# A change to a kernel

A Trainium2 kernel in raw Bass. Each change is traced through the code before it is run; then its result is given, and at the end why.

## The inputs

From the reference program:

~~~python
D_MODEL = 1024
BATCH = 1
SEQ = 512
DEPTH = 1
CTX_LEN = 256
GRID_W = 64
D_MIX = D_MODEL
D_ATTN = D_MIX // 2
D_CONV = D_MIX - D_ATTN
HEAD_DIM = 64
N_Q_HEADS = D_ATTN // HEAD_DIM
N_KV_HEADS = 2
GROUP = N_Q_HEADS // N_KV_HEADS
ROPE_AXIS_DIM = HEAD_DIM // 2
ROPE_THETA = 10000.0
Q_BLOCK = 128
CONV_WIDTH = 31
CONV_PAD = (CONV_WIDTH - 1) // 2
EPS = 1e-6
Q_LO, Q_HI = 0, D_ATTN
K_LO, K_HI = Q_HI, Q_HI + N_KV_HEADS * HEAD_DIM
V_LO, V_HI = K_HI, K_HI + N_KV_HEADS * HEAD_DIM
ZA_LO, ZA_HI = V_HI, V_HI + D_ATTN
GLU_LO, GLU_HI = ZA_HI, ZA_HI + 2 * D_CONV
ZC_LO, ZC_HI = GLU_HI, GLU_HI + D_CONV
D_IN = ZC_HI
N_MIXERS = 2
MIX_WIDTH = 3 * D_MODEL // 4
MEM_WIDTH = D_MODEL - MIX_WIDTH
MEM_HEADS = 4
MEM_HEAD_DIM = MEM_WIDTH // MEM_HEADS
MEM_TOKENS = 256
RWKV_HEADS = MIX_WIDTH // HEAD_DIM
DECAY_LORA = 64
ICLR_LORA = 64
GATE_LORA = 128
RWKV_COLS = 3 * MIX_WIDTH + DECAY_LORA + ICLR_LORA + GATE_LORA
RWKV_IN = RWKV_COLS + MEM_WIDTH
D_FF = 4 * D_MODEL
def setup_inputs(seed=0):
    out = dict(first_inputs(seed))
    for name, value in second_inputs(seed + 1).items():
        if name != "x":
            out[name + "_2"] = value
    return out
def setup_inputs(seed=0):
    import zlib
    import numpy as np
    out = dict(_drawn_inputs(seed))
    spreads = {}
    factors = {'ctx': 3.117,
     'b_mod': 2.964,
     'q_norm_w': 8.0,
     'k_norm_w': 8.0,
     'conv_b': 7.034,
     'conv_ln_w': 3.613,
     'conv_ln_b': 8.0,
     'b_pw': 5.864,
     'mem_norm_g_2': 8.0,
     'mem_q_norm_g_2': 8.0,
     'mem_k_norm_g_2': 8.0,
     'rw_w2_2': 4.837,
     'rw_a0_2': 3.578,
     'rw_k_k_2': 11.239,
     'rw_lnx_g_2': 11.696,
     'rw_lnx_b_2': 55.264,
     'norm_ffn_g_2': 3.637,
     'rw_r_k_2': 3.107}
    for name, (base, spread) in spreads.items():
        noise = np.random.default_rng([zlib.crc32(name.encode()), seed]).standard_normal(out[name].shape)
        drawn = base * np.exp(spread * noise) if base else spread * noise
        out[name] = jnp.asarray(drawn.astype(out[name].dtype))
    for name, factor in factors.items():
        out[name] = (out[name] * factor).astype(out[name].dtype)
    return out
~~~

## The kernel

This version passes the check below. Parts that the changes do not touch are left out, as marked.

~~~python
from contextlib import ExitStack
import numpy as np
import concourse.bass as bass
from concourse import mybir
F32 = mybir.dt.float32
F32R = mybir.dt.float32r
ALU = mybir.AluOpType
ACT = mybir.ActivationFunctionType
AX = mybir.AxisListType.X
P = 128
D = 1024
DK = D // P
S = 512
# ... lines 14 to 23 left out
NP = 6
# ... lines 25 to 28 left out
LEVELS = (2, 4, 8, 16, 32)
# ... lines 30 to 40 left out
RING = 6
# ... lines 42 to 45 left out
MU_CHAIN = 2 * len(LEVELS)
# ... lines 47 to 68 left out
TAB = [("cos", S), ("sin", S), ("reset", S), ("rot", P), ("heads", P), ("ones", P), ("ident", P),
       ("before", P), ("upto", P), ("m1", P)] + [(f"m{b}", P) for b in LEVELS]
# ... lines 71 to 76 left out
BLOCKS = (["kmem0", "kmem1"]
# ... lines 78 to 82 left out
          + ["wdad", "gd"] + [f"{x}_{p}" for p in range(NP) for x in "krv"] + ["qm0", "qm1"]
# ... lines 84 to 87 left out
BLOCK_AT = {n: i for i, n in enumerate(BLOCKS)}
IN_BLOCKS = BLOCKS[BLOCK_AT["a0"]:BLOCK_AT["gate0"]]
PAIR_BLOCKS = BLOCKS[BLOCK_AT["wdad"]:BLOCK_AT["mix0"]]
SPLIT = IN_BLOCKS + BLOCKS[BLOCK_AT["out0"]:]
SPLIT_AT = {n: i for i, n in enumerate(SPLIT)}
SLOT = [b % RING for b in range(BLOCK_AT["wdad"])]
SLOT += [n % 2 for n in range(len(PAIR_BLOCKS))]
SLOT += [(SLOT[-1] + 1 + n) % RING for n in range(len(BLOCKS) - len(SLOT))]
USES = [SLOT[:b + 1].count(SLOT[b]) for b in range(len(BLOCKS))]
BEFORE = [max((a for a in range(b) if SLOT[a] == SLOT[b]), default=None) for b in range(len(BLOCKS))]
# ... lines 98 to 104 left out
def beside_level(p, b):
    last = {LEVELS[0]: ["gm"], LEVELS[1]: ["gv"], LEVELS[3]: ["gg"]}.get(b, []) if p else []
    following = {LEVELS[1]: ["v"], LEVELS[3]: ["bon"]}.get(b, []) if p + 1 < NP else []
    return [f"{x}_{p - 1}" for x in last] + [f"{x}_{p + 1}" for x in following]
QZ_BLOCKS = [f"q{j}" for j in range(NQ)] + [f"zc{i}" for i in range(CK)] + [f"za{j}" for j in range(NQ)]
def psum_order():
# ... lines 111 to 138 left out
    add(*(f"out{m}" for m in range(DK)), "h1_sum", "wdad", "gd")
# ... lines 140 to 148 left out
    for p in range(NP):
# ... lines 150 to 154 left out
        for n, b in enumerate(LEVELS):
# ... lines 156 to 158 left out
            add(*(f"{'xn' if b != LEVELS[-1] else 'xf'}{b}_{p}_{g}" for g in range(NG)))
# ... lines 160 to 188 left out
    last, count, at, plan = [None] * 8, [0] * 8, 0, {}
# ... lines 190 to 192 left out
        before = []
# ... lines 194 to 199 left out
        at = here + n
# ... lines 201 to 207 left out
def build(nc, small, tables, xT, ctxT, memT, weights, saved, outT):
    plan = psum_plan()
    with ExitStack() as ctx:
# ... lines 211 to 223 left out
        ring = sb("ring", P, RING, D)
# ... lines 225 to 258 left out
        at = 16 * S
# ... lines 260 to 271 left out
        at = 0
# ... lines 273 to 292 left out
        WH = [over("in_weights_high", "work", 0, P, 2, D)]
        WL = [over("in_weights_low", "work", DK * S, P, 2, D)]
        WH.append(over("out_weights_high", "work", 0, P, 2, D))
        WL.append(over("out_weights_low", "work", 16 * S, P, 2, D))
        WH.append(over("pair_weights_high", "ring", 2 * D, P, 2, D))
        WL.append(over("pair_weights_low", "ring", 4 * D, P, 2, D))
        WH.append(over("weights_high", "work", 2 * FH_TILES * S, P, 2, D))
        WL.append(over("weights_low", "work", 2 * FH_TILES * S + 2 * D, P, 2, D))
# ... lines 301 to 349 left out
        k_blocks, r_ready, key_step, gn_done = map(sem, ("k_blocks_ready", "r_blocks_ready", "key_step", "gn_done"))
        x_first = sem("inverse_started")
        gn_sq, gn_rs = sem("gn_squares"), sem("gn_rstd")
        w_high, w_low, half_used = map(sem, ("weights_high_ready", "weights_low_ready", "first_down_block_used"))
# ... lines 354 to 360 left out
            b, n, _, _ = plan[name]
            return psum[rows, b * S:b * S + (w or n * S)]
        def bank4(name):
            return bank(name).rearrange("p (g t) -> p g t", g=G)
        def is_full(name):
            return full[plan[name][0]], plan[name][2]
        def is_free(name):
            return free[plan[name][0]], plan[name][2]
        def group(q):
            return sum(q >= SPLIT_AT[n] for n in ("out0", "wdad", "mix0"))
        def split_used(q):
            name = SPLIT[q]
            if not name.startswith("down"):
                return is_full({"k": "kx", "v": "vx"}.get(name, name))
            product, b = name.rsplit("_", 1)
            if int(b) == DOWN_BLOCKS - 1:
                return is_full(product)
            firsts = [n for n in SPLIT if n.startswith("down") and not n.endswith(f"_{DOWN_BLOCKS - 1}")]
            return half_used, firsts.index(name) + 1
        def full_inc(ins, name):
            ins.then_inc(full[plan[name][0]], 1)
        def free_inc(ins, name):
            ins.then_inc(free[plan[name][0]], 1)
        sigmoids = ([(f"g{i}", True, is_free(f"a{i}")) for i in range(CK)]
                    + [(f"zc{i}", False, is_free(f"zc{i}")) for i in range(CK)]
                    + [(f"za{j}", False, is_free(f"za{j}")) for j in range(NQ)]
                    + [(f"conv{i}", False, (conv_act, i + 1)) for i in range(CK)]
                    + [("wd", False, (low_used, 1)), ("gd_sig", False, None)]
                    + [(f"{x}_{p}", True, None) for p in range(NP) for x in "wA"])
        sig_at, kept = {}, 0
        for n, (name, frees, _) in enumerate(sigmoids):
            kept += not frees
            sig_at[name] = (n, is_free(name) if frees else (sig_exp, kept))
        heads = ([("kmem0", is_free("kmem0")), ("kmem1", is_free("kmem1")), ("kx", (k_ready, 1)),
                  ("kc", is_free("kc"))] + [(f"q{j}", (q_ready, j + 1)) for j in range(NQ)]
                 + [("qm0", is_free("qm0")), ("qm1", is_free("qm1"))])
        head_at = {name: n for n, (name, _) in enumerate(heads)}
        block = ctx.enter_context(nc.Block())
        @block.sync
        def _(sp):
            sp.dma_start(MEM, memT).then_inc(mem_in, 16)
            sp.dma_start(TB[:, 3 * S:], tables[:, 3 * S:]).then_inc(tables_in, 16)
            sp.dma_start(SV[:], small).then_inc(small_in, 16)
            sp.dma_start(CTX, ctxT).then_inc(ctx_in, 16)
            mod_seen = 0
            for b, name in enumerate(BLOCKS):
                if b == BLOCK_AT["shift4"]:
                    sp.dma_start(X[:], xT).then_inc(x_in, 16)
                if b == BLOCK_AT["scale4"]:
                    sp.dma_start(TB[:, 0:3 * S], tables[:, 0:3 * S]).then_inc(token_tables_in, 16)
                if b == BLOCK_AT["k_0"]:
                    for m in range(DK):
                        sp.wait_ge(*is_free(f"out{m}"))
                        sp.dma_start(saved[:, m, :], X[:, m, :]).then_inc(x_saved, 16)
                if b == BLOCK_AT["mix0"]:
                    sp.wait_ge(*is_full("qm1"))
                    sp.wait_ge(x_saved, 16 * DK)
                    sp.dma_start(X[:], saved).then_inc(x_in, 16)
                if BEFORE[b] is not None:
                    before = last_product(BLOCKS[BEFORE[b]])
                    if before in SPLIT_AT and BLOCKS[BEFORE[b]] not in ("k", "v"):
                        sp.wait_ge(w_low, SPLIT_AT[before] + 1)
                    elif before is None:
                        mod_seen += 1
                        sp.wait_ge(mod_block_used, mod_seen)
                    else:
                        sp.wait_ge(*is_full(before))
                sp.dma_start(ring[:, SLOT[b], :], weights[b]).then_inc(slot[SLOT[b]], 16)
            for m in range(DK):
                sp.wait_ge(*is_free(f"down{HALVES - 1}_{m}"))
                sp.dma_start(outT[:, m, :], X[:, m, :]).then_inc(out_stored, 16)
            sp.wait_ge(out_stored, 16 * DK)
        @block.gpsimd
        def _(pool):
            pool.memset(GLU, 0.0).then_inc(zeroed, 1)
            pool.wait_ge(*is_free(f"out{DK - 1}"))
            pool.memset(TZ, 0.0).then_inc(zeroed, 1)
            pool.wait_ge(*is_full("h1_sum"))
            for z in (ABD, BBD, KBD, RBD[0], VBD, H[0][:, 0, :]):
                pool.memset(z, 0.0).then_inc(zeroed, 1)
# ... lines 441 to 447 stand in the diff
                    pool.wait_ge(*is_full(f"mrk_{p - 1}_{NG - 1}"))
                for rows, cs in ((slice(0, DH), slice(0, DH)), (slice(DH, P), slice(DH, P))):
# ... lines 450 to 455 stand in the diff
            pool.wait_ge(v_ready, NP)
            pool.wait_ge(*is_free(f"bon_{NP - 1}"))
            pool.memset(QMZ, 0.0).then_inc(zeroed, 1)
        @block.tensor
        def _(pe):
            order = iter(psum_order())
            def take(name, w=None, rows=slice(0, P)):
                assert next(order)[0] == name, name
                for before in plan[name][3]:
                    pe.wait_ge(*is_free(before))
                return bank(name, w, rows)
            def loaded(name):
                b = BLOCK_AT[name]
                pe.wait_ge(slot[SLOT[b]], 16 * USES[b])
                return ring[:, SLOT[b], :]
            def sum_over(name, src, n, w, each=None):
                out = take(name, w)
                for k in range(n):
                    if each:
                        pe.wait_ge(each[0], each[1] + k)
                    last = pe.matmul(out, tab("ones"), src(k), start=k == 0, stop=k == n - 1)
                full_inc(last, name)
            def project(block_name, name, src, w=S, each=None):
                wt = loaded(block_name)
                out = take(name, w)
                for k in range(DK):
                    if each:
                        pe.wait_ge(each[0], each[1] + k)
                    last = pe.matmul(out, wt[:, k * P:(k + 1) * P], src(k), start=k == 0, stop=k == DK - 1)
                full_inc(last, name)
            def split_product(block_name, out, high, low, order=range(DK), first=True, last=True, each=None):
                q = SPLIT_AT[block_name]
                pe.wait_ge(w_high, q + 1)
                pe.wait_ge(w_low, q + 1)
                for n, k in enumerate(order):
                    if each:
                        each(n, k)
                    wh, wl = (w[group(q)][:, q % 2, k * P:(k + 1) * P] for w in (WH, WL))
                    pe.matmul(out, wh, high(k), start=first and n == 0, stop=False)
                    pe.matmul(out, wh, low(k), start=False, stop=False)
                    ins = pe.matmul(out, wl, high(k), start=False, stop=last and n == len(order) - 1)
                return ins
            def in_product(block_name, name, each=None):
                full_inc(split_product(block_name, take(name), lambda k: UH[:, k, :], lambda k: UL[:, k, :],
                                       each=each), name)
            def one(name, stationary, moving, w=S):
                full_inc(pe.matmul(take(name, w), stationary, moving, start=True, stop=True), name)
            def head_sums(n, w=S):
                pe.wait_ge(head_sq, n + 1)
                one(f"hs{n}", tab("heads"), HS[:, n % 2, 0:w], w)
            def rotate(n, name):
                pe.wait_ge(*is_free(name))
                one(f"rot{n}", tab("rot"), QW[:])
            def modulation(g):
                lo, hi = take(f"{g}_lo", rows=slice(0, 2)), take(f"{g}_hi", rows=slice(0, 2))
                for k in range(DK):
                    wt = loaded(f"{g}{k}")
                    a = pe.matmul(lo, SILU_C[:, k, :], wt[:, 0:S], start=k == 0, stop=k == DK - 1)
                    b = pe.matmul(hi, SILU_C[:, k, :], wt[:, S:D], start=k == 0, stop=k == DK - 1)
                    if k < DK - 1:
                        b.then_inc(mod_block_used, 1)
                full_inc(a, f"{g}_lo")
                full_inc(b, f"{g}_hi")
            def modulation_turn(g, rows):
                pe.wait_ge(*is_free(f"{g}_lo"))
                pe.wait_ge(*is_free(f"{g}_hi"))
                out = take(f"{g}_t", 2 * DK)
                for k in range(DK):
                    last = pe.transpose(out[:, 2 * k:2 * k + 2], rows[0:2, k * P:(k + 1) * P],
                                        tab("ident")[0:2, 0:2])
                full_inc(last, f"{g}_t")
            pe.wait_ge(tables_in, 16)
            pe.wait_ge(squares, 1)
            sum_over("mem_sum", lambda k: SQ[:, k, 0:SM], DK, SM)
            pe.wait_ge(squares, 2)
            sum_over("ctx_sum", lambda k: SQ[:, k, SM:SM + SC], DK, SC)
            pe.wait_ge(normed, 1)
            for i in range(2):
                project(f"kmem{i}", f"kmem{i}", lambda k: MEM[:, k, :], SM)
            head_sums(0, SM)
# ... lines 536 to 659 left out
            for x in ("wdad", "gd"):
                full_inc(split_product(x, take(x), lambda k: UHX[:, k, :], lambda k: UL[:, k, :],
                                       each=pair_tile if x == "wdad" else None), x)
# ... lines 663 to 725 left out
            project_part("k_0", 0, DK)
            low_rank(0)
            project_part("r_0", 0, DK)
            project_part("v_0", 0, DK)
# ... lines 730 to 732 left out
            project_part("k_1", 0, DK)
            project_part("r_1", 0, DK)
            kk_sum(1)
            for p in range(NP):
                pe.wait_ge(bd_ready, p + 1)
                pe.wait_ge(k_blocks, p + 1)
# ... lines 739 to 751 left out
                for b in LEVELS:
# ... lines 753 to 759 left out
                    if p and b == LEVELS[0]:
                        gn_mean(p - 1)
                    if p and b == LEVELS[1]:
                        gn_square(p - 1)
                    if p and b == LEVELS[3]:
                        gate_low_rank(p - 1)
                    if p + 1 < NP and b == LEVELS[1]:
                        project_part(f"v_{p + 1}", 0, DK // 2)
                    if p + 1 < NP and b == LEVELS[3]:
                        bonus_sum(p + 1)
                    if p == NP - 1:
                        memory_unit(2 * LEVELS.index(b))
                    for g in range(NG):
                        pe.wait_ge(*is_free(f"xp{b}_{p}_{g}"))
                        pe.wait_ge(*is_free(f"xt{b}_{p}_{g}"))
                        if b != LEVELS[-1]:
# ... lines 776 to 778 left out
                        if p + 1 < NP and b == LEVELS[1] and g == 0:
                            project_part(f"v_{p + 1}", DK // 2, DK)
                    if p == NP - 1:
                        memory_unit(2 * LEVELS.index(b) + 1)
# ... lines 783 to 787 left out
                for g in range(NG):
                    pe.wait_ge(*is_free(f"xf{LEVELS[-1]}_{p}_{g}"))
# ... lines 790 to 863 left out
        def _(act):
# ... lines 865 to 933 left out
            def weights_high(q):
                first = q < 2 or group(q) != group(q - 2)
                if not first:
                    act.wait_ge(*split_used(q - 2))
                elif group(q) == 0:
                    act.wait_ge(*is_full("x_sum"))
                elif group(q) == 1:
                    act.wait_ge(*is_full("cvar"))
                elif group(q) == 2:
                    act.wait_ge(w_low, SPLIT_AT["out7"] + 1)
                else:
                    act.wait_ge(*is_full(f"y_{NP - 1}_{NG - 1}"))
                b = BLOCK_AT[SPLIT[q]]
                act.wait_ge(slot[SLOT[b]], 16 * USES[b])
                act.activation(WH[group(q)][:, q % 2, :], ring[:, SLOT[b], :], ACT.Copy).then_inc(w_high, 1)
# ... lines 949 to 954 left out
            for n, x in enumerate(IN_BLOCKS):
# ... lines 956 to 971 left out
                if n > SPLIT_AT["q0"] and n <= SPLIT_AT["q0"] + NQ:
# ... lines 973 to 1009 left out
            weights_high(SPLIT_AT["out0"])
            weights_high(SPLIT_AT["out0"] + 1)
# ... lines 1012 to 1014 left out
            for m in range(DK):
                if m + 2 < DK:
                    weights_high(SPLIT_AT["out0"] + m + 2)
                act.wait_ge(*is_free(f"out{m}"))
                act.activation(SQ1[:, m, :], X[:, m, :], ACT.Square).then_inc(res_squares, 1)
            weights_high(SPLIT_AT["wdad"])
            weights_high(SPLIT_AT["gd"])
# ... lines 1022 to 1026 left out
            def shift_start(name, n, out):
                act.wait_ge(*is_full(name))
                act.activation(out, bank(name), ACT.Copy, scale=MU1[:, n:n + 1]).then_inc(partial, 1)
                if group(SPLIT_AT[name] + 2) == 2:
                    weights_high(SPLIT_AT[name] + 2)
            act.wait_ge(consts_ready, 1)
            shift_start("wdad", MU_WDAD, T1)
            shift_start("gd", MU_GD, T2)
            act.wait_ge(*is_free("wdad"))
            sigmoid("wd", T1[0:DH, :], scale=-2.0, rows=slice(0, DH))
            act.wait_ge(*is_free("gd"))
# ... lines 1038 to 1046 left out
            def pair_inputs(p):
# ... lines 1048 to 1062 left out
                shift_start(f"r_{p}", MU_PAIR + 3 * p + 1, R0)
# ... lines 1064 to 1067 left out
            def pair_values(p):
                if p:
                    act.wait_ge(v_ready, p)
                shift_start(f"v_{p}", MU_PAIR + 3 * p + 2, V0)
            def value_blocks(p):
                act.wait_ge(*is_free(f"v_{p}"))
# ... lines 1074 to 1089 left out
            for p in range(NP):
# ... lines 1091 to 1093 left out
                for b in LEVELS:
                    for g in range(NG):
                        copy_out(f"xt{b}_{p}_{g}", XT[g])
                    if p == NP - 1:
                        memory_unit(2 * LEVELS.index(b))
                        memory_unit(2 * LEVELS.index(b) + 1)
                    if p and b == LEVELS[0]:
                        gn_squares(p - 1)
                    if p and b == LEVELS[1]:
                        gn_rstd(p - 1)
                    if p + 1 < NP and b == LEVELS[1]:
                        pair_values(p + 1)
                    if p + 1 < NP and b == LEVELS[2]:
# ... lines 1107 to 1123 left out
            weights_high(SPLIT_AT["mix0"])
# ... lines 1125 to 1133 left out
            for q in range(SPLIT_AT["mix0"], len(SPLIT)):
# ... lines 1135 to 1156 left out
        def _(vec):
# ... lines 1158 to 1220 left out
            def weights_low(q):
                b = BLOCK_AT[SPLIT[q]]
                vec.wait_ge(w_high, q + 1)
                vec.tensor_tensor(WL[group(q)][:, q % 2, :], ring[:, SLOT[b], :],
                                  WH[group(q)][:, q % 2, :].bitcast(F32), ALU.subtract).then_inc(w_low, 1)
            def normed_low(n, k):
                vec.wait_ge(u_high, n * DK + k + 1)
                vec.tensor_tensor(UL[:, k, :], U[:, k, :], (UH, UHX, UH)[n][:, k, :].bitcast(F32), ALU.subtract).then_inc(u_low, 1)
            for k in range(DK + 1):
# ... lines 1230 to 1234 left out
                if k == DK // 2 + 1:
                    vec.wait_ge(*is_full("vmem"))
                    weights_low(0)
            weights_low(1)
# ... lines 1239 to 1282 left out
            for n, x in enumerate(IN_BLOCKS):
                if n + 2 < len(IN_BLOCKS):
                    weights_low(n + 2)
# ... lines 1286 to 1294 left out
                if n > SPLIT_AT["q0"] and n <= SPLIT_AT["q0"] + NQ:
# ... lines 1296 to 1307 left out
                    more -= hi - lo
            convolve(2, taps - 2 * TAPS, TAPS)
            def row_max(i, name, w):
                vec.wait_ge(*is_full(name))
                one = slice(i % 4, i % 4 + 1)
                link(vec.tensor_reduce(ROWMAX[:, one], bank(name, w), AX, ALU.max))
                vec.tensor_scalar(NEGMAX[:, one], ROWMAX[:, one], -DH ** -0.5, None, ALU.mult).then_inc(negmax, 1)
            def divide(i, name, probs):
                vec.wait_ge(*is_free(name))
                one = slice(i % 4, i % 4 + 1)
                link(vec.reciprocal(ROWINV[:, one], ROWSUM[:, one]))
                vec.tensor_scalar(probs, probs, ROWINV[:, one], None, ALU.mult).then_inc(probs_scaled, 1)
            def divide_pair(u):
                for h in range(2):
                    vec.wait_ge(*is_free(f"s{u}_{h}"))
                i = 2 * u % 4
                link(vec.reciprocal(ROWINV[:, i:i + 2], ROWSUM[:, i:i + 2]))
                for h in range(2):
                    probs = PR[(2 * u + h) % PROBS]
                    vec.tensor_scalar(probs, probs, ROWINV[:, i + h:i + h + 1], None,
                                      ALU.mult).then_inc(probs_scaled, 1)
            def gated_heads(j):
                vec.wait_ge(*is_full(f"o{j}"))
                free_inc(vec.tensor_tensor(CAT[:, j, :], bank(f"o{j}"), ZA[:, j, :], ALU.mult), f"o{j}")
            vec.wait_ge(*is_free("za3"))
            for u in range(STEPS + VALUE_LAG):
                if u >= QT + VALUE_LAG and (u - VALUE_LAG) % QT == 0:
                    gated_heads((u - VALUE_LAG) // QT - 1)
                if 15 <= u < 15 + CK:
                    n = u - 15
                    vec.wait_ge(*is_full(f"pw{n}"))
                    free_inc(scaled_product(CAT[:, NQ + n, :], bank(f"pw{n}"), col("b_pw", n), ZC[:, n, :], ALU.add),
                             f"pw{n}")
                if u == 7:
                    vec.wait_ge(*is_full("cmean"))
                    for n in range(CK):
                        ins = scaled_sum(CV[:, n, :], bank("cmean"), -1.0 / (CK * P), CV[:, n, :])
                    free_inc(ins, "cmean")
                if u < STEPS:
                    for h in range(2):
                        row_max(2 * u + h, f"s{u}_{h}", SKEYS)
                if 1 <= u <= STEPS:
                    divide_pair(u - 1)
                if CONV_STEP * u < TAPS:
                    convolve(3, CONV_STEP * u, min(CONV_STEP * (u + 1), TAPS))
                if u == 2:
                    modulation_columns("gate", 2, "b_gate")
                if u in (9, 10):
                    vec.wait_ge(conv_rs, 1)
                    for n in (2 * u - 18, 2 * u - 17):
                        link(scaled_product(CV[:, n, :], CV[:, n, :], col("ln_w", n), RS[:, 1, :]))
                        vec.tensor_scalar(CV[:, n, :], CV[:, n, :], col("ln_b", n), None, ALU.add).then_inc(conv_ln, 1)
                if u in (10, 12):
                    for n in (u - 10, u - 9):
                        denominator(f"conv{n}")
                if u in (11, 13):
                    for n in (u - 11, u - 10):
                        s = sigmoid_of(f"conv{n}")
                        vec.tensor_tensor(CV[:, n, :], CV[:, n, :], s, ALU.mult).then_inc(conv_act, 1)
            gated_heads(NQ - 1)
            vec.wait_ge(conv_out, CK)
            weights_low(SPLIT_AT["out0"])
            for n, k in enumerate(OUT_ORDER):
                vec.wait_ge(out_high, n + 1)
                vec.tensor_tensor(OUTL[:, k, :], CAT[:, k, :], OUTH[:, k, :].bitcast(F32), ALU.subtract
                                  ).then_inc(out_low, 1)
            weights_low(SPLIT_AT["out0"] + 1)
            vec.wait_ge(*is_free("gate_t"))
            for m in range(DK):
                if m + 2 < DK:
                    weights_low(SPLIT_AT["out0"] + m + 2)
                vec.wait_ge(*is_full(f"out{m}"))
                free_inc(scaled_sum(X[:, m, :], bank(f"out{m}"), MOD[:, 2, m, 0:1], X[:, m, :]), f"out{m}")
                if m > 1:
                    add_squares(SQ1, m - 1, (res_squares, m))
            add_squares(SQ1, DK - 1, (res_squares, DK))
            def normalise(n, row, gain, behind=None):
                vec.wait_ge(rstd, n)
                for k in range(DK + 1):
                    if k < DK:
# ... lines 1388 to 1406 stand in the diff
            denominator("gd_sig")
            def memory_queries(i):
                vec.wait_ge(zeroed, 10)
                vec.wait_ge(head_rs, 9 + i)
                scaled_product(QMZ[0:DH, 0, i, :], bank(f"qm{i}", S, slice(0, DH)), col("mqn", 0, slice(0, DH)),
                               HR[0:DH, i, :])
                free_inc(scaled_product(QMZ[DH:P, 1, i, :], bank(f"qm{i}", S, slice(DH, P)),
                                        col("mqn", 0, slice(DH, P)), HR[DH:P, i, :]), f"qm{i}")
            def memory_heads(j):
                vec.wait_ge(*is_full(f"mo{j}"))
                free_inc(vec.tensor_copy(CAT[:, NP + j, :], bank(f"mo{j}")), f"mo{j}")
            def memory_unit(i):
                if i == 8 + MAHEAD + 1:
                    memory_heads(0)
                if i < MUNITS:
                    row_max(i, f"e{i}", SM)
                if 1 <= i <= MUNITS:
                    divide(i - 1, f"e{i - 1}", MPR[:, (i - 1) % (MAHEAD + 1), :])
# ... lines 1425 to 1433 stand in the diff
            def chunks(x, rows):
                return x[rows, :].rearrange("p (c t) -> p c t", c=NC)
            def running_sums(p):
                vec.wait_ge(sig_out, sig_at[f"w_{p}"][0] + 1)
                if p:
                    vec.wait_ge(k_blocks, p)
                link(vec.tensor_tensor_scan(LG, tab("reset"), EL, 0.0, ALU.mult, ALU.add))
                vec.tensor_tensor(T1, LG, EL, ALU.subtract).then_inc(scan_done, 1)
            def changed_key(p):
                vec.wait_ge(sig_out, sig_at[f"A_{p}"][0] + 1)
                link(vec.tensor_scalar(QW[:], AV, col("k_a", p), KA1[:, p:p + 1], ALU.mult, ALU.add))
                vec.wait_ge(*is_free(f"k_{p}"))
                link(vec.tensor_tensor(QW[:], QW[:], K0, ALU.mult))
                vec.wait_ge(*is_free(f"r_{p}"))
                scaled_product(T2, R0, col("r_k", p), QW[:]).then_inc(bonus_in, 1)
            def least_norm(p):
                vec.wait_ge(*is_full(f"kks_{p}"))
                free_inc(vec.tensor_scalar(HR[:, 0, :], bank(f"kks_{p}"), KK_LEAST, None, ALU.max), f"kks_{p}")
            def bonus(p):
                vec.wait_ge(*is_free(f"v_{p}"))
                if p >= 2:
                    vec.wait_ge(gn_done, p - 1)
                vec.wait_ge(*is_full(f"bon_{p}"))
                free_inc(vec.tensor_tensor(BV[p % 2], bank(f"bon_{p}"), V0, ALU.mult), f"bon_{p}")
            def blocks_r(p):
                vec.wait_ge(exps_done, p + 1)
                vec.tensor_copy(ELC[p % 2], EL[:, C - 1:S:C])
                vec.wait_ge(zeroed, 7 if p == 0 else 9)
                if p >= 2:
                    vec.wait_ge(*is_full(f"rp_{p - 2}_{NG - 1}"))
                blocks_of(RBD[p % 2], lambda o, r: vec.tensor_tensor(o, chunks(R0, r), chunks(EL, r), ALU.mult)
                          ).then_inc(r_ready, 1)
            def unit_key(p):
                vec.wait_ge(kk_rs, p + 1)
                scaled_product(KKN, K0, col("k_k", p), HR[:, 0, :]).then_inc(key_step, 1)
            def blocks_a(p):
                vec.wait_ge(key_step, 3 * p + 1)
                if p:
                    vec.wait_ge(*is_full(f"mrk_{p - 1}_{NG - 1}"))
                blocks_of(ABD, lambda o, r: vec.scalar_tensor_tensor(
                    out=o, in0=chunks(KKN, r), scalar=-1.0, in1=chunks(T1, r), op0=ALU.mult, op1=ALU.mult)
                          ).then_inc(key_step, 1)
            def blocks_b(p):
                vec.wait_ge(key_step, 3 * p + 2)
                vec.tensor_tensor(KKN, KKN, AV, ALU.mult).then_inc(key_step, 1)
                vec.wait_ge(key_step, 3 * p + 3)
                blocks_of(BBD, lambda o, r: vec.tensor_tensor(o, chunks(KKN, r), chunks(LG, r), ALU.mult)
                          ).then_inc(bd_ready, 1)
            def gn_centre(p):
                vec.wait_ge(*is_full(f"gm_{p}"))
                free_inc(scaled_sum(CAT[:, p, :], bank(f"gm_{p}"), -1.0 / DH, CAT[:, p, :]), f"gm_{p}")
            def gn_finish(p):
                o = CAT[:, p, :]
                vec.wait_ge(gn_rs, p + 1)
                link(scaled_product(o, o, col("lnx_g", p), HR[:, 1, :]))
                scaled_sum(o, o, col("lnx_b", p), BV[p % 2], ALU.add).then_inc(gn_done, 1)
            def gate(p):
                o = CAT[:, p, :]
                vec.wait_ge(gn_done, p + 1)
                vec.wait_ge(*is_full(f"gg_{p}"))
                free_inc(vec.tensor_tensor(o, bank(f"gg_{p}"), o, ALU.mult), f"gg_{p}")
            def mixed_low(n):
                k = CAT_ORDER[n]
                vec.wait_ge(cat_high, n + 1)
                vec.tensor_tensor(CATL[:, k, :], CAT[:, k, :], CATH[:, k, :].bitcast(F32), ALU.subtract
                                  ).then_inc(cat_low, 1)
            for p in range(2):
                denominator(f"w_{p}")
                denominator(f"A_{p}")
# ... lines 1503 to 1514 stand in the diff
                    blocks_a(0)
                    blocks_b(0)
                else:
                    blocks_r(1)
            for p in range(NP):
                for g in range(NG):
                    vec.wait_ge(*is_full(f"nt_{p}_{g}"))
                    free_inc(vec.tensor_tensor(NT[g], bank4(f"nt_{p}_{g}"), tab4("before"), ALU.mult), f"nt_{p}_{g}")
                for g in range(NG):
                    vec.wait_ge(*is_full(f"nn_{p}_{g}"))
                    free_inc(vec.tensor_tensor(XN[g], bank4(f"nn_{p}_{g}"), tab4("m1"), ALU.mult), f"nn_{p}_{g}")
                    vec.wait_ge(*is_free(f"nn_{p}_{g}"))
                    vec.tensor_tensor(XN[g], XN[g], tab4("ident"), ALU.add).then_inc(x_first, 1)
                for x, out, mask in (("mak", MAK, "before"), ("mrb", MRB, "upto"), ("mrk", MRK, "upto")):
                    for g in range(NG):
                        vec.wait_ge(*is_full(f"{x}_{p}_{g}"))
                        free_inc(vec.tensor_tensor(out[g], bank4(f"{x}_{p}_{g}"), tab4(mask), ALU.mult),
                                 f"{x}_{p}_{g}")
                for b in LEVELS:
                    for g in range(NG):
                        name = f"xp{b}_{p}_{g}"
                        vec.wait_ge(*is_full(name))
                        free_inc(vec.tensor_tensor(XP[g], bank4(name), tab4(f"m{b}"), ALU.mult), name)
                    if p and b == LEVELS[0]:
                        gn_centre(p - 1)
                    if p == NP - 1:
                        memory_unit(2 * LEVELS.index(b))
                    if p + 1 < NP and b == LEVELS[1]:
                        blocks_a(p + 1)
                    if p + 1 < NP and b == LEVELS[2]:
                        pair_input(p + 1, "v")
                    if p + 1 < NP and b == LEVELS[3]:
                        blocks_b(p + 1)
                    for g in range(NG):
                        name, x, odd = ((f"xn{b}_{p}_{g}", XN[g], 0) if b != LEVELS[-1]
                                        else (f"xf{b}_{p}_{g}", XT[g], 1))
                        vec.wait_ge(*is_full(name))
                        new, old = (y.rearrange("p g (n two b) -> p (g n) two b", two=2, b=b)[:, :, odd, :]
                                    for y in (bank4(name), x))
                        free_inc(vec.tensor_tensor(old, new, old, ALU.add), name)
                    if p == NP - 1:
                        memory_unit(2 * LEVELS.index(b) + 1)
                    if p and b == LEVELS[2]:
                        gn_finish(p - 1)
# ... lines 1559 to 1566 stand in the diff
                            bonus(p + 1)
                for g in range(NG):
                    vec.wait_ge(*is_full(f"gt_{p}_{g}"))
                    free_inc(vec.tensor_tensor(GT[g], bank4(f"gt_{p}_{g}"), tab4("ident"), ALU.add), f"gt_{p}_{g}")
                for g in range(NG):
                    vec.wait_ge(*is_full(f"rp_{p}_{g}"))
                    free_inc(vec.tensor_tensor(RP[g], bank4(f"rp_{p}_{g}"), RBD[p % 2][:, g * G:(g + 1) * G, :], ALU.add),
                             f"rp_{p}_{g}")
                for g in range(NG):
                    vec.wait_ge(*is_full(f"f_{p}_{g}"))
                    free_inc(vec.tensor_tensor(FB[g], bank4(f"f_{p}_{g}"),
                                               ELC[p % 2][:, g * G:(g + 1) * G, None].to_broadcast([P, G, P]), ALU.mult),
                             f"f_{p}_{g}")
                    vec.wait_ge(*is_free(f"f_{p}_{g}"))
                def outputs(g):
                    name = f"y_{p}_{g}"
                    vec.wait_ge(*is_full(name))
                    y = CAT[:, p, g * G * C:(g + 1) * G * C].rearrange("p (c t) -> p c t", c=G)
                    vec.tensor_copy(y[0:DH], bank4(name)[0:DH, :, 0:DH])
                    free_inc(vec.tensor_copy(y[DH:P], bank4(name)[DH:P, :, DH:P]), name)
                for n in range(NC - 1):
                    name = f"h_{p}_{n}"
                    vec.wait_ge(*is_full(name))
                    g, c = divmod(n, G)
                    g1, c1 = divmod(n + 1, G)
                    free_inc(scaled_sum(H[g1][:, c1, :], bank(name, P), ELC[p % 2][:, n:n + 1], FB[g][:, c, :]), name)
                    if n == G + 1:
                        outputs(0)
                    if p == NP - 1:
                        memory_unit(MU_CHAIN + n)
                    if p == NP - 2 and n == G:
                        memory_queries(0)
                    if p + 2 < NP:
                        if n == 0:
                            denominator(f"w_{p + 2}")
                        if n == 1:
                            denominator(f"A_{p + 2}")
                        if n == 3:
# ... lines 1605 to 1617 stand in the diff
                    blocks_r(p + 2)
                elif p + 1 < NP:
                    memory_queries(1)
            gn_centre(NP - 1)
            for n in range(3):
                mixed_low(n)
            weights_low(SPLIT_AT["mix0"])
            gn_finish(NP - 1)
            gate(NP - 1)
            memory_heads(1)
            for n in range(3, DK - 1):
                mixed_low(n)
            mixed_low(DK - 1)
            vec.wait_ge(x_in, 32)
            for q in range(SPLIT_AT["mix0"], len(SPLIT) + 1):
                name = SPLIT[q - 1]
                if name.startswith("mix"):
                    m = int(name[3:])
                    vec.wait_ge(*is_full(name))
                    free_inc(vec.tensor_tensor(X[:, m, :], bank(name), X[:, m, :], ALU.add), name)
                    if m > 1:
                        add_squares(SQ2, m - 1, (res_squares, DK + m))
                    if m == DK - 1:
                        add_squares(SQ2, m, (res_squares, DK + m + 1))
                        normalise(5, 1, "g_ffn", lambda k: normed_low(2, k))
                if name.startswith("up"):
                    m = int(name[2:])
                    t = m % FH_TILES
                    vec.wait_ge(h_high, m + 1)
                    vec.tensor_tensor(FL[:, t, :], FS[:, t, :], FH[:, t, :].bitcast(F32), ALU.subtract
                                      ).then_inc(h_low, 1)
                if name.endswith(f"_{DOWN_BLOCKS - 1}"):
                    product = name.rsplit("_", 1)[0]
                    m = int(product.split("_")[1])
                    vec.wait_ge(*is_full(product))
                    free_inc(vec.tensor_tensor(X[:, m, :], bank(product), X[:, m, :], ALU.add), product)
                if q + 1 < len(SPLIT):
                    weights_low(q + 1)
def tables_of_shapes():
    t = {}
    tok = np.arange(S)
    dim = np.arange(P) % DH
    half = DH // 2
    freq = (10000.0 ** (-(np.arange(0, half, 2, dtype=np.float32)) / np.float32(half))).astype(np.float32)
    pos = np.where((dim < half)[:, None], (tok // GRID_W)[None, :], (tok % GRID_W)[None, :]).astype(np.float32)
    ang = pos * freq[dim % (half // 2)][:, None]
    t["cos"], t["sin"] = np.cos(ang), np.sin(ang)
    t["reset"] = np.broadcast_to((tok % C != 0).astype(np.float32), (P, S))
    rot = np.zeros((P, P), np.float32)
    for d in range(P):
        if d % half < half // 2:
            rot[d + half // 2, d] = -1.0
            rot[d, d + half // 2] = 1.0
    t["rot"] = rot
    r, c = np.arange(P)[:, None], np.arange(P)[None, :]
    same = r // DH == c // DH
    t["heads"] = same
    t["ones"] = np.ones((P, P))
    t["ident"] = r == c
    t["before"] = same & (r < c)
    t["upto"] = same & (r <= c)
    def band(b):
        return (r // (2 * b) == c // (2 * b)) & (r // b % 2 == 1) & (c // b % 2 == 0)
    t["m1"] = band(1)
    for b in LEVELS:
        t[f"m{b}"] = band(b)
    return np.ascontiguousarray(np.concatenate([np.asarray(t[k], np.float32) for k, _ in TAB], axis=1))
def feature_major(x):
    return np.ascontiguousarray(x.T.reshape(-1, P, x.shape[0]).transpose(1, 0, 2))
def stationary(w, rows=None):
    w = w if rows is None else w[rows]
    return w.reshape(-1, P, w.shape[1]).transpose(1, 0, 2).reshape(P, -1)
def kernel(**inputs):
    import concourse.bacc as bacc
    from concourse.bass_utils import run_bass_kernel_spmd
    a = {k: np.asarray(v) for k, v in inputs.items()}
    w_in, w_mod, rw_in = a["w_in"][0], a["w_mod"][0], a["rw_in_2"][0]
    w_pw, w_out, w_kv = a["w_pw"][0], a["w_out"][0], a["w_mem_kv_2"]
    w_mix, w_up, w_down = a["w_out_2"][0], a["w_ff1_2"][0], a["w_ff2_2"][0]
    DA = NQ * P
# ... lines 1698 to 1704 left out
    def block(name):
# ... lines 1706 to 1714 left out
        if name == "wdad":
            return stationary(rw_in[:, 3 * MW:3 * MW + P])
        if name == "gd":
# ... lines 1718 to 1721 left out
        if name[1:2] == "_":
            at = "krv".index(name[0])
# ... lines 1724 to 1752 left out
        at = (A_AT if name[0] == "a" else G_AT) + int(name[1]) * P
# ... lines 1754 to 1757 left out
    two = np.concatenate
# ... lines 1759 to 1791 left out
~~~

## The check

Each version is built for the chip and then run in the instruction-level simulator with its race detector on. The run must end, and the outputs must be finite and agree with the reference within bounds. A version can fail by a data race, a semaphore race, a deadlock, NaN or inf, wrong values, a read of memory that it has not written, or a refusal by the build. The simulator fills memory that was never written with NaN and refuses most reads of bytes that still belong to an earlier tile.

## Change 1, to the kernel above

~~~diff
--- before.py
+++ after.py
@@ -441,7 +441,16 @@
             pool.wait_ge(normed, 2 + 2 * DK)
             pool.memset(RBD[1], 0.0).then_inc(zeroed, 1)
             pool.wait_ge(zeroed, 9)
+            def weights_low(name):
+                q = SPLIT_AT[name]
+                b = BLOCK_AT[name]
+                pool.wait_ge(w_high, q + 1)
+                pool.tensor_tensor(WL[group(q)][:, q % 2, :], ring[:, SLOT[b], :],
+                                   WH[group(q)][:, q % 2, :].bitcast(F32), ALU.subtract).then_inc(w_low, 1)
+            for name in ("wdad", "gd", "k_0", "r_0", "v_0", "k_1", "r_1"):
+                weights_low(name)
             for p in range(NP):
+                pool.wait_ge(w_low, SPLIT_AT[f"r_{p}" if p > 1 else "r_1"] + 1)
                 pool.wait_ge(bonus_in, p + 1)
                 pool.wait_ge(exps_done, p + 1)
                 if p:
@@ -450,6 +459,10 @@
                     k3, l3 = (x[rows, :].rearrange("p (c t) -> p c t", c=NC) for x in (QW[:], LG))
                     ins = pool.tensor_tensor(KBD[rows, :, cs], k3, l3, ALU.mult)
                 ins.then_inc(k_blocks, 1)
+                if p:
+                    for name in PAIR_BLOCKS[PAIR_BLOCKS.index(f"v_{p}"):][:3]:
+                        pool.wait_ge(k_blocks, p + 1)
+                        weights_low(name)
             pool.wait_ge(k_blocks, NP)
             pool.wait_ge(bd_ready, NP)
             pool.wait_ge(r_ready, NP)
@@ -1388,19 +1401,15 @@
                         scaled_product(U[:, k, :], X[:, k, :], col(gain, k), RS[:, row, :]).then_inc(normed, 1)
                     if k and behind:
                         behind(k - 1)
-            weights_low(SPLIT_AT["wdad"])
-            weights_low(SPLIT_AT["gd"])
             normalise(4, 0, "g_mix", lambda k: normed_low(1, k))
             def shift_end(name, n, m, out):
                 vec.wait_ge(partial, n)
                 return scaled_sum(out[:, 1:S], bank(name)[:, 0:S - 1], col("mu", m), out[:, 1:S])
             free_inc(shift_end("wdad", 1, MU_WDAD, T1), "wdad")
-            weights_low(SPLIT_AT["wdad"] + 2)
             vec.wait_ge(*is_free("wdad"))
             vec.wait_ge(zeroed, 2)
             vec.tensor_copy(TZ[DH:P, 1, :], T1[DH:P, :])
             free_inc(shift_end("gd", 2, MU_GD, T2), "gd")
-            weights_low(SPLIT_AT["gd"] + 2)
             denominator("wd", slice(0, DH))
             s = sigmoid_of("wd", slice(0, DH))
             vec.tensor_scalar(TZ[0:DH, 0, :], s, 2.0, -1.0, ALU.mult, ALU.add).then_inc(low_used, 1)
@@ -1425,9 +1434,6 @@
             def pair_input(p, x):
                 i = "krv".index(x)
                 free_inc(shift_end(f"{x}_{p}", 3 + 3 * p + i, MU_PAIR + 3 * p + i, (K0, R0, V0)[i]), f"{x}_{p}")
-            def weights_after(p, x):
-                if group(SPLIT_AT[f"{x}_{p}"] + 2) == 2:
-                    weights_low(SPLIT_AT[f"{x}_{p}"] + 2)
             def blocks_of(out, make):
                 a = make(out[0:DH, :, 0:DH], slice(0, DH))
                 return make(out[DH:P, :, DH:P], slice(DH, P))
@@ -1503,12 +1509,10 @@
                 running_sums(p)
                 for x in "kr":
                     pair_input(p, x)
-                    weights_after(p, x)
                 changed_key(p)
                 least_norm(p)
                 if p == 0:
                     pair_input(0, "v")
-                    weights_after(0, "v")
                     bonus(0)
                     blocks_r(0)
                     unit_key(0)
@@ -1559,8 +1563,6 @@
                     if p and b == LEVELS[3]:
                         gate(p - 1)
                     if p + 1 < NP:
-                        if b == LEVELS[2]:
-                            weights_after(p + 1, "v")
                         if b == LEVELS[0]:
                             unit_key(p + 1)
                         if b == LEVELS[3]:
@@ -1605,13 +1607,9 @@
                             running_sums(p + 2)
                         if n == 4:
                             pair_input(p + 2, "k")
-                        if n == 5:
-                            weights_after(p + 2, "k")
                 if p + 2 < NP:
                     pair_input(p + 2, "r")
                 outputs(1)
-                if p + 2 < NP:
-                    weights_after(p + 2, "r")
                 if p + 2 < NP:
                     changed_key(p + 2)
                     least_norm(p + 2)
~~~

### Trace

**Step 1. The diff by hunk.**
- Hunk 1: Pool gets its own `weights_low(name)`: it reads `ring` and `WH[2]`, writes `WL[2]`, waits on `w_high` and increments `w_low`. Seven calls precede the pair loop, and a `w_low` wait heads each trip.
- Hunk 2: for p >= 1, after `k_blocks`, three more calls start at `v_p`.
- Hunk 3: DVE loses the calls for wdad, gd, k_0, r_0.
- Hunk 4: `weights_after` is removed.
- Hunks 5 to 7: DVE's calls after k, r and v of each pair go, in the prologue, at `LEVELS[2]`, at n == 5 and after `outputs(1)`.

**Step 2. Is every block covered once, in order?** `PAIR_BLOCKS` is wdad, gd, then k, r, v for six pairs, then qm0, qm1: 2 + 18 + 2 = 22. Pool does 7 first (through r_1). Trip 1 does v_1, k_2, r_2. Trip 3 does v_3, k_4, r_4. Trip 5 does `[v_5:][:3]` = v_5, qm0, qm1. The sum is 7 + 5·3 = 22, in SPLIT order, so count q + 1 still names block q within the group.

**Step 3. Can the two producers of `w_low` mix?** Entering: Pool waits `w_high >= SPLIT_AT["wdad"] + 1`, and ACT's `weights_high` for the first two blocks of group 2 waits `w_low >= SPLIT_AT["out7"] + 1`. All DVE increments of groups 0 and 1 are therefore in before Pool's first. Leaving: DVE's `weights_low(SPLIT_AT["mix0"])` waits `w_high` for mix0, and ACT raises that only after `is_full(y_5_last)`. The PE projects qm1 under `w_low >= q + 1`, and the memory units of trip 5 use its result through `QMZ`. The exact PE line for qm1 is left out, but the queries are consumed in trip 5's memory units. Pool's last increment precedes DVE's next one.

**Step 4. Are Pool's operands ordered?** The read of `ring[:, SLOT[b], :]` follows ACT's wait on `slot[...]`, carried by `w_high`. The read of `WH` follows the same ACT instruction's increment. The write to `WL[2][:, q % 2]` must follow the PE's use of block q-2: for k_0, ACT first waits `split_used(wdad)` = full(wdad), so the PE is done. For the first two blocks, `WL[2]` lies on ring slots 4 and 5. Their out-weight readers are ACT (program order before `w_high`) and DVE (`w_low` through out7, which ACT awaited). The ring reload in sync waits `w_low >= SPLIT_AT[before] + 1`, now raised by Pool on completion. mix0 lands on slot 2 behind `is_full("qm1")`. These accesses are closed.

**Step 5. Is the instruction legal on Pool?** All operands are SBUF, [128, 1024], two 4-byte inputs starting at partition 0; the subtraction uses the bitcast of `WH` exactly as DVE did. The Trainium skill's GPSIMD reference bars only PSUM for such an operation and prices elementwise work at about twice DVE. It does not say how a float32r output behaves on Pool; the ordinary elementwise path computes in fp32. This stays a small build risk. The same page warns that Pool cores do not wait for each other between instructions: here each core reads its own partitions of data from ACT and DMA, and nothing Pool wrote one instruction earlier.

**Step 6. Does the start hang?** Pool reaches wdad after `normed >= 2 + 2*DK`, the end of DVE's `normalise(4)`. That needs rstd and ACT's `u_high`; ACT's `weights_high(wdad)` and `(gd)` need DVE's out7 and their own ring loads. No part needs Pool's wdad. `zeroed` is 1 + 1 + 6 + 1 = 9 there, so DVE's `zeroed, 2` is already met. Then wdad and gd let the PE run; ACT's `shift_start("wdad")` raises k_0 and `shift_start("gd")` raises r_0. Next k_0 raises v_0, r_0 raises k_1, v_0 raises r_1.

**Step 7. Does delaying KBD of pair 0 behind r_1 close a cycle?** `k_blocks` 1 now needs full(v_0) and ACT's shift of v_0. The PE order is k_0, low_rank(0), r_0, v_0. DVE's trip 0 runs `running_sums(0)` without a `k_blocks` wait, and `pair_input(0, "v")` precedes trip 1's `running_sums(1)`, the first DVE wait on `k_blocks`. The `partial` counts 3, 4, 5, 6 put ACT's v_0 before k_1. ACT's lines inside `pair_inputs` are left out; no printed line makes v_0 depend on `k_blocks`. No cycle is visible.

**Step 8. Steady trips.** Pool trip 1 needs `bonus_in` 2, `exps_done` 2 (DVE awaits the latter in the prologue's `blocks_r(1)`) and full of mrk_0. The PE needs v_1 at `LEVELS[1]` of trip 0, after mrk_0 since DVE masks mrk before the levels. So KBD(1), then v_1, then k_2 can issue. r_2 needs ACT's `pair_values(1)` at `LEVELS[1]`, which needs full(v_1), already supplied. Pool trip 3: `bonus_in` 4 comes from `changed_key(3)` at the end of DVE trip 1, then mrk_2, then v_3 for the PE's level 1 of trip 2. Trip 5: `changed_key(5)` ends DVE trip 3, mrk_4 opens the PE's trip 4, v_5 goes to level 1, qm0 follows r_5's shift and qm1 follows v_5's shift, before `memory_queries(0)` at n == G. The head wait on `r_p` for p >= 2 concerns Pool's own earlier increment.

**Step 9. Could the PE want k_{p+2} before mrk_p?** The old DVE code had k_2 ready in the prologue; now it follows mrk_0 and v_1. The PE line projecting it is left out, but DVE takes it at n == 4 of the state chain, well after v_{p+1}. A position before mrk_p would hang, and nothing printed puts it there.

**Step 10. Waits lost on DVE.** Each removed call waited `w_high >= q + 1`, reached after ACT's shift of block q-2. The neighbouring `shift_end` waits `partial`, raised by ACT's read of the same bank. For `bonus(0)` after `pair_input(0, "v")`, `is_free(v_0)` orders `V0`. For `changed_key`, `is_free(k_p)` and `is_free(r_p)` order `K0` and `R0`. T1's copy keeps `is_free("wdad")`. Overwriting QW and LG stays behind `running_sums`' `k_blocks` wait. Nothing relied on the removed waits in the printed lines.

**Step 11. Weighing.** No fault follows from the printed lines. The riskiest new access is Pool's write of `WL[2]`, closed by `pool.wait_ge(w_high, q + 1)` through ACT's `split_used(q - 2)`. What remains is a hang through an unprinted PE or ACT order, then a refusal of the Pool operand type. The forecast is a pass.

Verdict before the run: it passes the check (chance of passing: 77 in 100).

### Result

The version passed the check. It also gave the right result on a Trainium2 chip.

## Why change 1 passed

A near version failed with a data race:

~~~text
RaceCondition: Serialization hazard (Pool instruction with Q7 core 4 reading SBUF partitions 64-79 then Pool instruction with Q7 core 0 reading SBUF partitions 64-79): the earlier instruction is Pool instruction #21 and engine Pool is only synchronized with Pool instructions through #19 when the current instruction issues; two Q7 cores both reading, or both writing, the same 16 SBUF partitions at the same time can corrupt data and hang the Pool engine (seen on trn2 hardware). Make the Pool engine wait for the earlier instruction's completion before it issues the current one.
Earlier instruction:
[cut]
~~~

From that version to this one:

~~~diff
--- before.py
+++ after.py
@@ -451,4 +451,5 @@
                 weights_low(name)
             for p in range(NP):
+                pool.wait_ge(w_low, SPLIT_AT[f"r_{p}" if p > 1 else "r_1"] + 1)
                 pool.wait_ge(bonus_in, p + 1)
                 pool.wait_ge(exps_done, p + 1)
@@ -461,4 +462,5 @@
                 if p:
                     for name in PAIR_BLOCKS[PAIR_BLOCKS.index(f"v_{p}"):][:3]:
+                        pool.wait_ge(k_blocks, p + 1)
                         weights_low(name)
             pool.wait_ge(k_blocks, NP)
~~~

`weights_low` on Pool reads all 128 partitions from start 0, so Q7 core 4 reads partitions 64-79. The KBD product over `slice(DH, P)` starts at 64, so its core 0 reads those same partitions. Consecutive Pool instructions do not hold the cores together, so both could read at once.

The near version's message names this order: core 4 first, then core 0, with Pool synchronized only through #19 while the earlier instruction is #21. In the printed Pool code only a `weights_low` subtraction reads at full height, and only the second-half KBD product reads from partition 64, so the pair is a subtraction followed by that product. Which trip it was is not printed.

`pool.wait_ge(w_low, SPLIT_AT[f"r_{p}" if p > 1 else "r_1"] + 1)` closes it. In trip 0 it awaits r_1, the last of seven calls. From trip 2 it awaits r_p, the last block of the previous trip. Trip 1 needs no new wait, since trip 0 adds no split.

`pool.wait_ge(k_blocks, p + 1)` closes the reverse order, KBD's upper half and then a full-height subtraction. The printed message does not show that order failing.

The deciding rule, two cores reading or both writing the same 16 partitions, comes from the message. The missing barrier between Pool instructions also stands in the Trainium skill's GPSIMD reference.

The trace in hindsight. Steps 2 to 4 carried the forecast: 7 + 15 = 22 blocks, one producer of `w_low` at a time, and reuse of `WL[2]` behind `split_used`. The hazard that the two added waits close was missed.

Step 5 is false: "here each core reads its own partitions". Partitions 64-79 belong to core 4 in `weights_low` and to core 0 in the upper KBD product.

Step 10 is false: "Each removed call waited `w_high >= q + 1`, reached after ACT's shift of block q-2". For wdad and gd, ACT issues `weights_high` before any shift; the claim fits the other 20 blocks.

Step 8 saw the head wait but not its purpose. Steps 3, 7 and 9 rested partly on left-out lines. The pass settles their hang doubts and step 5's doubt about the float32r output; the chip run also gave the right result.

To carry over. When full-height work moves onto Pool beside instructions that start at partition 64, map Q7 cores from each operand's start partition, and check for a completion wait at every switch between the two forms, in both directions.
